# A change to a kernel

A Trainium2 kernel in raw Bass. Each change is traced through the code before it is run; then its result is given, and at the end why.

## The inputs

From the reference program:

~~~python
D_MODEL = 2048
BATCH = 1
SEQ = 512
DEPTH = 1
DEC_BATCH = 8
DEC_SEQ = 1
PAST_LEN = 4096
PAGE_SIZE = 128
D_HG = D_MODEL // 2
D_NSA = D_MODEL - D_HG
HG_DK = 128
HG_DV = 128
HG_HEADS = D_HG // HG_DK
HG_CHUNK = 32
NSA_DH = 64
NSA_HEADS = D_NSA // NSA_DH
NSA_KV_HEADS = 4
NSA_GROUP = NSA_HEADS // NSA_KV_HEADS
KV_DIM = NSA_KV_HEADS * NSA_DH
CMP_L = 32
CMP_D = 16
CMP_R = CMP_L // CMP_D
CMP_HID = 2 * NSA_DH
SLC_L = 64
N_SEL = 16
WINDOW = 512
SLC_QBLK = 16
WIN_QBLK = 128
D_IN = 4 * D_HG + 2 * D_NSA + 6 * KV_DIM + 3 * NSA_HEADS
ALPHA = (2.0 * DEPTH) ** 0.25
BETA = (8.0 * DEPTH) ** -0.25
LN_EPS = 1e-5
RMS_EPS = 1e-6
FORCED_SCORE = 1e4
kernel_name = 'hymba_hgrn2_nsa_decode_step'
_drawn_inputs = setup_inputs
def setup_inputs(seed: int = 0) -> dict:
    key = jax.random.key(seed)
    ks = jax.random.split(key, 16)
    nrm = jax.random.normal
    f32 = jnp.float32
    n_pages = PAST_LEN // PAGE_SIZE
    n_pool = (DEC_BATCH * n_pages * 5) // 4
    win_buf = min(WINDOW, PAST_LEN)
    x_prompt = nrm(ks[0], (BATCH, SEQ, D_MODEL), f32)
    x_sample = nrm(ks[1], (DEC_BATCH, DEC_SEQ, D_MODEL), f32)
    cache_kv = nrm(ks[2], (DEPTH, n_pool, PAGE_SIZE, 4, NSA_KV_HEADS, NSA_DH), f32)
    cache_win = nrm(ks[3], (DEPTH, DEC_BATCH, win_buf, 2, NSA_KV_HEADS, NSA_DH), f32)
    state_hgrn = 0.5 * nrm(ks[4], (DEPTH, DEC_BATCH, HG_HEADS, HG_DK, HG_DV), f32)
    page_table = jax.random.permutation(ks[5], n_pool)[:DEC_BATCH * n_pages].reshape(DEC_BATCH, n_pages).astype(jnp.int32)
    w_in = nrm(ks[6], (DEPTH, D_MODEL, D_IN), f32) * D_MODEL ** -0.5
    hg_lb = nrm(ks[7], (DEPTH + 1, D_HG), f32)
    hg_norm_g = 1.0 + 0.02 * nrm(ks[8], (DEPTH, D_HG), f32)
    cmp_w1 = nrm(ks[9], (DEPTH, 2, CMP_L, NSA_DH, CMP_HID), f32) * (CMP_L * NSA_DH) ** -0.5
    cmp_w2 = nrm(ks[10], (DEPTH, 2, CMP_HID, NSA_DH), f32) * CMP_HID ** -0.5
    cmp_pe = 0.5 * nrm(ks[11], (DEPTH, 2, CMP_L, NSA_DH), f32)
    w_out = nrm(ks[12], (DEPTH, D_MODEL, D_MODEL), f32) * (BETA * D_MODEL ** -0.5)
    ln_g = 1.0 + 0.02 * nrm(ks[13], (DEPTH, D_MODEL), f32)
    ln_b = 0.02 * nrm(ks[14], (DEPTH, D_MODEL), f32)
    return {'x_prompt': x_prompt, 'x_sample': x_sample, 'cache_kv': cache_kv, 'cache_win': cache_win,
            'state_hgrn': state_hgrn, 'page_table': page_table, 'w_in': w_in, 'hg_lb': hg_lb,
            'hg_norm_g': hg_norm_g, 'cmp_w1': cmp_w1, 'cmp_w2': cmp_w2, 'cmp_pe': cmp_pe,
            'w_out': w_out, 'ln_g': ln_g, 'ln_b': ln_b}
def setup_inputs(seed=0):
    import zlib
    import numpy as np
    out = dict(_drawn_inputs(seed))
    spreads = {}
    factors = {'cache_kv': 7.487, 'hg_norm_g': 8.0, 'ln_g': 2.755, 'ln_b': 2.788}
    for name, (base, spread) in spreads.items():
        noise = np.random.default_rng([zlib.crc32(name.encode()), seed]).standard_normal(out[name].shape)
        drawn = base * np.exp(spread * noise) if base else spread * noise
        out[name] = jnp.asarray(drawn.astype(out[name].dtype))
    for name, factor in factors.items():
        out[name] = (out[name] * factor).astype(out[name].dtype)
    return out
~~~

## The kernel

This version passes the check below. Parts that the changes do not touch are left out, as marked.

~~~python
from contextlib import ExitStack
import numpy as np
import concourse.bass as bass
from concourse import mybir
F32 = mybir.dt.float32
I32 = mybir.dt.int32
U32 = mybir.dt.uint32
ALU = mybir.AluOpType
ACT = mybir.ActivationFunctionType
AX_X = mybir.AxisListType.X
P = 128
D = 2048
KT = D // P
# ... lines 14 to 18 left out
HG = 8
# ... lines 20 to 80 left out
def _prompt_constants():
    c = np.zeros((P, L_N), np.float32)
    r = np.arange(P)
    for n, L in enumerate(LEVELS):
        s, t = r[:, None], r[None, :]
        c[:, L_LEV + n * P:L_LEV + (n + 1) * P] = (
            (s // (2 * L) == t // (2 * L)) & (s % (2 * L) < L) & (t % (2 * L) >= L))
    c[:, L_LEV + 7 * P:L_LEV + 8 * P] = np.eye(P)
    c[:, L_RST:L_RST + SEQ] = (np.arange(SEQ) % P != 0)
    for q in range(NQT):
        c[:, L_CM + 32 * q:L_CM + 32 * q + PCMP] = (
            np.arange(PCMP)[None, :] * CD + CL - 1 <= q * P + r[:, None])
    return c
def _semaphores(nc, ctx, prefix=""):
    made = []
    def release():
        nc.clear_and_free_semaphores(made)
        nc.all_engine_barrier()
    def sem(name):
        made.append(nc.alloc_semaphore(prefix + name))
        return made[-1]
    ctx.callback(release)
    return sem
class Leads:
    def __init__(self, *sems):
        self.sems = sems
    def give(self, eng):
        for s in self.sems:
            eng.sem_inc(s, 1)
    def after(self, eng, s, n):
        eng.wait_ge(s, n + any(s is x for x in self.sems))
def hgrn_phase(nc, io, keep):
    const, masks, oT = keep["const"], keep["masks"], keep["oT"]
    cst = lambda a, n: const[:, a:a + n]
    ident, ones = cst(C_ID, P), cst(C_ONE, P)
    with ExitStack() as ctx:
        sb = lambda name, shape, dt=F32: ctx.enter_context(nc.sbuf_tensor(name, shape, dt))
        ps = lambda name, shape: ctx.enter_context(nc.psum_tensor(name, shape, F32))
        sem = _semaphores(nc, ctx)
        xT, w = keep["xT"], keep["w"]
        raw = [sb(n, [P, T]) for n in ("hfT", "hiT", "hqT", "hgT")]
        hf, hi, hq, hg = raw
        lbin = sb("lbin", [P, 2, HG])
        lbx = sb("lbx", [P, 5, HG])
        normg = sb("normg", [P, HG])
        hp = sb("hp", [P, 4])
        en, ep = sb("en", [P, T]), sb("ep", [P, T])
        fT, kT = sb("fT", [P, T]), sb("kT", [P, T])
        logf, A = sb("logf", [P, SEQ]), sb("A", [P, SEQ])
        EA, kd = sb("EA", [P, SEQ]), sb("kd", [P, SEQ])
        qA = sb("qA", [P, SEQ])
        X = [sb(f"X{L}", [P, SEQ]) for L in LEVELS]
        Vn, kdn = sb("Vn", [P, NQT, P]), sb("kdn", [P, NQT, P])
        M, AT = sb("M", [P, NLEV, P]), sb("AT", [P, NQT, P])
        St = sb("St", [P, NQT, P])
        Sold, Snew = sb("Sold", [P, NB, P]), sb("Snew", [P, NB, P])
        vrow = sb("vrow", [NB, P])
        vB = sb("vB", [P, NB, P])
        osb, sq, rs, gg = sb("osb", [P, T]), sb("sq", [P, T]), sb("rs", [P, T]), sb("gg", [P, T])
        pj = [ps(f"pj{n}", [P, 2, 512]) for n in range(2)]
        lev = ps("lev", [P, NLEV, P])
        pO = ps("pO", [P, 512])
        pM = ps("pM", [P, NQT, P])
        x_in, par_in, pgp_in = [sem(f"x_in{a}") for a in range(8)], sem("par_in"), sem("pgp_in")
        w_first = [sem(f"w_first{a}") for a in range(3)]
        w_in = [sem("w_in0"), sem("w_in1")]
        proj, evac = sem("proj"), sem("evac")
        lb_m, lb_s, lb_e, lb_r = sem("lb_m"), sem("lb_s"), sem("lb_e"), sem("lb_r")
        hp_ready = sem("hp_ready")
        exps, fk, fk1, lf, scan = sem("exps"), sem("fk"), sem("fk1"), sem("lf"), sem("scan")
        dlev, elev, xlev = sem("dlev"), sem("elev"), sem("xlev")
        dlast, elast, kd_r, qa_r = sem("dlast"), sem("elast"), sem("kd_r"), sem("qa_r")
        v_t, v_e, s_t, s_e = sem("v_t"), sem("v_e"), sem("s_t"), sem("s_e")
        v_out, vb_in, kv_r, sf, snew = sem("v_out"), sem("vb_in"), sem("kv_r"), sem("sf"), sem("snew")
        kd_t, kd_e, ds = sem("kd_t"), sem("kd_e"), sem("ds")
        lv, mk, at, st = sem("lv"), sem("mk"), sem("at"), sem("st")
        gs, o_c = sem("gs"), sem("o_c")
        o_p, o_e, sqs, ms, lnm, rs_r = sem("o_p"), sem("o_e"), sem("sqs"), sem("ms"), sem("lnm"), sem("rs_r")
        eg, g1, g2, gg_r, nr, fin = sem("eg"), sem("g1"), sem("g2"), sem("gg_r"), sem("nr"), sem("fin")
        old_in, st_out, new_out = sem("old_in"), sem("st_out"), sem("new_out")
        leads = Leads(st, o_e, lnm, fk, fin, at, st_out, new_out, snew)
        after = leads.after
        block = ctx.enter_context(nc.Block())
        @block.gpsimd
        def _(pool):
            leads.give(pool)
        @block.sync
        def _(sp):
            for a in range(4):
                sp.dma_start(w[0][:, 4 * a:4 * a + 4], io["w_in"][0][:, 4 * a:4 * a + 4]).then_inc(
                    w_first[a] if a < 3 else w_in[0], 16)
                for k in (4 * a, 4 * a + 2):
                    sp.dma_start(xT[:, k:k + 2], io["xT"][:, k:k + 2]).then_inc(x_in[k // 2], 16)
            sp.dma_start(w[1], io["w_in"][1]).then_inc(w_in[1], 16)
            sp.dma_start(lbin[:], io["hg_lb"]).then_inc(par_in, 16)
            sp.dma_start(normg[:], io["norm_g"]).then_inc(par_in, 16)
            sp.dma_start(const[:], io["const"]).then_inc(par_in, 16)
            sp.dma_start(masks[:], io["masks"]).then_inc(par_in, 16)
            sp.dma_start(keep["pgp"][:], io["pages"].rearrange("o (c g) -> (o c) g", g=NPAGE // 2)).then_inc(pgp_in, 16)
            def load(h, js):
                for j in js:
                    after(sp, proj, 4 * h + j - 1)
                    sp.dma_start(w[j % 2], io["w_in"][bass.ds(4 * h + j, 1)]
                                 .rearrange("a p k e -> p (a k) e")).then_inc(w_in[j % 2], 16)
            def load_kept(s):
                after(sp, proj, 4 * HG + s - 1)
                sp.dma_start(w[s % 2], io["w_in"][4 * HG + KV0 + s]).then_inc(w_in[s % 2], 16)
            def states(h, last):
                after(sp, st, 4 * h + 4)
                sp.dma_start(io["hgrn_prompt"][bass.ds(h, 1)].rearrange("a k v -> k (a v)"),
                             St[:, 3, :]).then_inc(st_out, 16)
                after(sp, snew, h + 1)
                sp.dma_start(io["hgrn_sample"][:, bass.ds(h, 1)].rearrange("b a k v -> k (b a) v"),
                             Snew[:]).then_inc(new_out, 16)
                if not last:
                    load_state(h + 1)
            def load_state(h):
                sp.dma_start(Sold[:], io["state"][:, bass.ds(h, 1)]
                             .rearrange("b a k v -> k (b a) v")).then_inc(old_in, 16)
# ... lines 200 to 219 left out
        def _(pe):
            def project(h, j, first, end):
                b = j % 2
                entry = isinstance(h, int) and h == 0 and j == 0
                if first == 0:
                    if not entry:
                        after(pe, w_in[b], 32 * h + 16 * (j // 2 + 1))
                    if not (isinstance(h, int) and 4 * h + j < 2):
                        after(pe, evac, 4 * h + j - 1)
                for k in range(first, end):
                    if entry and k % 4 == 0:
                        after(pe, w_first[k // 4] if k < 12 else w_in[0], 16)
                    if entry and k % 2 == 0:
                        after(pe, x_in[k // 2], 16)
                    for a in range(2):
                        mm = nc.tensor.matmul(pj[b][:, a, 0:TH], w[b][:, k, :], xT[:, k, a * TH:(a + 1) * TH],
                                              start=(k == 0), stop=(k == KT - 1))
                if end == KT:
                    mm.then_inc(proj, 1)
# ... lines 239 to 273 left out
                    after(pe, at, 4 * h + c + 1)
                    nc.tensor.matmul(pO[:, cols], Vn[:, c, :], AT[:, c, :], start=True, stop=(c == 0))
                    if c:
                        after(pe, st, 4 * h + c)
                        after(pe, qa_r, h + 1)
                        nc.tensor.matmul(pO[:, cols], St[:, c - 1, :], qA[:, cols], start=False, stop=True)
                after(pe, st, 4 * h + 4)
                after(pe, snew, h + 1)
                for b in range(NB):
                    mm = nc.tensor.matmul(pM[:, 0, b:b + 1], Snew[:, b, :], hq[:, SEQ + b:SEQ + b + 1],
                                          start=True, stop=True)
                mm.then_inc(o_p, 1)
            def mean_squares(h):
                after(pe, sqs, h + 1)
                after(pe, mk, 4 * h + 4)
                nc.tensor.matmul(lev[:, 0:4, :], ones, sq[:, 0:SEQ], start=True, stop=True)
                nc.tensor.matmul(lev[:, 4, 0:NB], ones, sq[:, SEQ:T], start=True, stop=True).then_inc(ms, 1)
            for j in range(4):
                project(0, j, 0, KT)
            after(pe, par_in, 64)
            with pe.Fori(0, HG - 1) as i:
                project(i + 1, 0, 0, KT)
                turn_values(i)
                project(i + 1, 1, 0, 8)
                turn_decayed(i)
                project(i + 1, 1, 8, KT)
                state_terms(i)
                levels(i, 0)
                project(i + 1, 2, 0, 8)
                levels(i, 1)
                project(i + 1, 2, 8, 12)
                levels(i, 2)
                project(i + 1, 2, 12, KT)
                levels(i, 3)
                project(i + 1, 3, 0, 8)
                outputs(i)
                project(i + 1, 3, 8, KT)
                mean_squares(i)
            h = HG - 1
            project(HG, 0, 0, KT)
            turn_values(h)
            project(HG, 1, 0, 8)
            turn_decayed(h)
            project(HG, 1, 8, KT)
            state_terms(h)
            levels(h, 0)
            project(HG, 2, 0, 4)
            levels(h, 1)
            project(HG, 2, 4, 8)
            levels(h, 2)
            project(HG, 2, 8, 12)
            levels(h, 3)
            project(HG, 2, 12, KT)
            project(HG, 3, 0, 3)
            outputs(h)
# ... lines 329 to 334 stand in the diff
                after(act, proj, 4 * h + j + 1)
                if free:
                    after(act, *free)
                nc.scalar.activation(raw[j][:].rearrange("p (a t) -> p a t", a=2), pj[j % 2][:, :, 0:TH],
                                     ACT.Copy).then_inc(evac, 1)
            def keep_strip(j):
                after(act, proj, 4 * HG + j + 1)
                nc.scalar.activation(keep["old"][:, j].rearrange("p (a t) -> p a t", a=2), pj[j % 2][:, :, 0:TH],
                                     ACT.Copy).then_inc(evac, 1)
            def first(h):
                after(act, evac, 4 * h + 1)
                after(act, fk, h)
                nc.scalar.activation(en[:], hf[:], ACT.Sigmoid)
                nc.scalar.activation(ep[:], hf[:], ACT.Sigmoid, scale=-1.0).then_inc(exps, 1)
                after(act, evac, 4 * h + 4)
                after(act, fin, h)
                nc.scalar.activation(gg[:], hg[:], ACT.Sigmoid).then_inc(eg, 1)
                after(act, fk1, h + 1)
                nc.scalar.activation(logf[:], fT[:, 0:SEQ], ACT.Ln).then_inc(lf, 1)
                after(act, dlast, h + 1)
                nc.scalar.activation(EA[:], A[:], ACT.Exp)
                nc.scalar.activation(kd[:], kd[:], ACT.Exp).then_inc(elast, 1)
                for n in range(7):
                    after(act, dlev, 7 * h + n + 1)
                    nc.scalar.activation(X[n][:], X[n][:], ACT.Exp).then_inc(elev, 1)
            def values(h):
                after(act, v_t, h + 1)
                nc.scalar.activation(Vn[:], pM[:], ACT.Copy).then_inc(v_e, 1)
            def give_values(h):
                after(act, s_e, h + 1)
                nc.scalar.dma_start(io["v_rows"], vrow[:]).then_inc(v_out, 16)
            def take_values(h):
                after(act, v_out, 16 * h + 16)
                after(act, snew, h)
                nc.scalar.dma_start(vB[:], io["v_rows"].unsqueeze(0).to_broadcast([P, NB, P])).then_inc(vb_in, 16)
            def decayed(h):
                after(act, kd_t, h + 1)
                nc.scalar.activation(kdn[:], pM[:], ACT.Copy).then_inc(kd_e, 1)
            def norm(h):
                after(act, ms, h + 1)
                nc.scalar.activation(rs[:, 0:SEQ].rearrange("p (a b) -> p a b", a=4), lev[:, 0:4, :], ACT.Ln,
                                     scale=1.0 / P, bias=const[:, C_EPS:C_EPS + 1]).then_inc(lnm, 1)
                nc.scalar.activation(rs[:, SEQ:T], lev[:, 4, 0:NB], ACT.Ln,
                                     scale=1.0 / P, bias=const[:, C_EPS:C_EPS + 1]).then_inc(lnm, 1)
                after(act, lnm, 2 * h + 2)
                nc.scalar.activation(rs[:], rs[:], ACT.Exp, scale=-0.5).then_inc(rs_r, 1)
            after(act, lb_s, 1)
            nc.scalar.activation(lbx[:, 1:3, :], lbx[:, 1:3, :], ACT.Exp).then_inc(lb_e, 1)
            for j in range(4):
                empty(0, j)
            with act.Fori(0, HG - 1) as i:
                first(i)
                empty(i + 1, 0)
                values(i)
                decayed(i)
# ... lines 390 to 519 left out
    def end(self):
        assert self.k == self.n, self.k
def need(eng, sem, n):
    if n > 0:
        eng.wait_ge(sem, n)
def middle_phase(nc, io, keep):
    const, oT, gS, qS, ngS = (keep[n] for n in ("const", "oT", "gS", "qS", "ngS"))
    xT, w = keep["xT"], keep["w"]
    w1, w2v, hb = keep["w1"], keep["w2v"], keep["hb"]
    ident = const[:, C_ID:C_ID + P]
    STEPS, NU = 2 * G, 1 + 2 * NQT
    SLOTS, LAG_T, LAG_V = STEPS * NU + 3, 2, 3
    OWN = (STEPS - 1) * NU + 2
    HEAD = NKV + 2
    order = [4 * HG + KV0 + s for s in range(NKV)] + [4 * HG + BG0, 4 * HG]
    for i in range(STEPS):
        if i + 1 < STEPS:
            order.append(4 * HG + i + 1)
        order.append(4 * HG + NG0 + i)
    q_strip = lambda i: NKV + 1 if i == 0 else HEAD + 2 * (i - 1)
    ng_strip = lambda i: HEAD + 2 * i + (i + 1 < STEPS)
    share = {}
    for i in range(STEPS):
        if i + 1 < STEPS:
            parts = [(q_strip(i + 1), n) for n in (3, 3, 3, 3, 4)] + [(ng_strip(i), 4)] * 4
        else:
            parts = [(ng_strip(i), 2)] * 8
        done = {}
        for u, (s, n) in enumerate(parts):
            a = done.get(s, 0)
            share[i * NU + u] = (s, a, a + n)
            done[s] = a + n
    with ExitStack() as ctx:
        sb = lambda name, shape, dt=F32: ctx.enter_context(nc.sbuf_tensor(name, shape, dt))
        ps = lambda name, shape: ctx.enter_context(nc.psum_tensor(name, shape, F32))
        sem = _semaphores(nc, ctx, "m_")
        old = keep["old"]
        Kr = sb("Kr", [P, 4, T])
        NV = sb("NV", [P, NQT, NKV * P])
        kvn = sb("kv_new", [NB, NKV * P])
        PT = sb("PT", [P, 2, 2, 13 * P])
        q = [sb(f"mq{n}", [P, T]) for n in range(2)]
        ng = [sb(f"mng{n}", [P, T]) for n in range(2)]
        th = sb("th", [P, T])
        gN = sb("gN", [P, NQT, P])
        kcT, vc = sb("kcT_p", [P, 2, PCMP]), sb("vc_p", [32, KVH * DH])
        cs, cneg = sb("cs", [P, 2, NQT, 32]), sb("cneg", [P, NQT, 32])
        cmx, cden, crd = sb("cmx", [P, 2 * NQT]), sb("cden", [P, 2 * NQT]), sb("crd", [P, 2, NQT])
        pe_in = sb("pe_in", [P, 2, CL // 2])
        mx, nm = [sb(f"mx{n}", [P, 2]) for n in range(2)], [sb(f"nm{n}", [P, 2]) for n in range(2)]
        den, rd = [sb(f"den{n}", [P, 2]) for n in range(2)], [sb(f"rd{n}", [P, 2]) for n in range(4)]
        flat = old[:].rearrange("p s t -> p (s t)")
        Pb = [flat[:, n * 1024:(n + 1) * 1024].rearrange("p (a n) -> p a n", a=2) for n in range(3)]
        PTc = flat[0:32, 3072:4096].rearrange("p (a n) -> p a n", a=2)
        flat = PT[:].rearrange("p b a n -> p (b a n)")
        sg, hs = (flat[:, a:a + 8 * PCMP].rearrange("p (a h n) -> p a h n", a=2, h=KVH) for a in (2560, 2816))
        bgT = flat[:, 3072:3072 + T]
        XT = flat[:, 0:2 * (KVH + 1) * CD // 2 * PSUB].rearrange("p (a h j n) -> p a h j n", a=2, h=KVH + 1, j=CD // 2)
        pj = ps("mpj", [P, 2, 512])
        pS = [ps(f"mpS{n}", [P, 2, 512]) for n in range(2)]
        pT, pO = ps("mpT", [P, 512]), ps("mpO", [P, 512])
        w_in, par_in, proj, evac = [sem("w_in0"), sem("w_in1")], sem("par_in"), sem("proj"), sem("evac")
        turned, copied, new_c, bg_s = sem("turned"), sem("copied"), sem("new_c"), sem("bg_s")
        rows_out, new_out = sem("rows_out"), sem("new_out")
        xc, bias_r = sem("xc"), sem("bias_r")
        hid, hsig, hs_r, kct, kc_r = sem("hid"), sem("hsig"), sem("hs_r"), sem("kct"), sem("kc_r")
        s_p, m_d, m_x, nm_r, p_e = sem("s_p"), sem("m_d"), sem("m_x"), sem("nm_r"), sem("p_e")
        c_w, rd_a, rd_r, sc_r, sc_v, pt = (sem(n) for n in ("c_w", "rd_a", "rd_r", "sc_r", "sc_v", "pt"))
        pe_a, pe_v, pv, th_r, ng_r, fin = sem("pe_a"), sem("pe_v"), sem("pv"), sem("th_r"), sem("ng_r"), sem("fin")
        cn = sem("cn")
        pag_w, pag_t, pag_f, row_r, x_read = sem("pag_w"), sem("pag_t"), sem("pag_f"), sem("row_r"), sem("x_read")
        pagw, pagf = th[0:2 * NB, 0:P].rearrange("p (g s) -> p g s", g=NPAGE // 2), th[:, P:P + 2 * NB]
        row, X1 = keep["row"], keep["X1"]
        block = ctx.enter_context(nc.Block())
        def home(s):
            if s < NKV:
                kind, hp = divmod(s, 2)
                return (Kr[:, (kind - 2) + hp, :] if kind in (2, 4) else
                        old[:, {0: 0, 1: 2, 3: 4, 5: 6}[kind] + hp, :])
            if s == NKV:
                return bgT
            for i in range(STEPS):
                if s == q_strip(i):
                    return q[i % 2][:]
                if s == ng_strip(i):
                    return ng[i % 2][:]
        def bank(s):
            return pS[0] if s < HEAD and s % 2 else pj
        def before(s):
            return s - 2 if s <= HEAD else s - 1
        def unit(U):
            i, u = divmod(U, NU)
            hp, g = divmod(i, G)
            br, qt = (None, None) if u == 0 else divmod(u - 1, NQT)
            return i, hp, g, br, qt
        def blocks(br, par, qt):
            return PT[:, br, par].rearrange("p (b n) -> p b n", n=P)[:, qt:4 * qt + 1:3, :]
        @block.sync
        def _(sp):
            sp.dma_start(pe_in[:], io["pe"]).then_inc(par_in, 16)
            sp.dma_start(w1[:], io["w1"]).then_inc(par_in, 16)
            sp.dma_start(w2v[:], io["w2"]).then_inc(par_in, 16)
            def load(s):
                need(sp, proj, s - 1)
                sp.dma_start(w[s % 2], io["w_in"][order[s]]).then_inc(w_in[s % 2], 16)
            def rows(name, a, n):
                for c in range(NQT):
                    sp.dma_start(io[name][c * P:(c + 1) * P], NV[:, c, a:a + n]).then_inc(rows_out, 16)
            for s in range(6, len(order)):
                load(s)
                if s == 11:
                    sp.wait_ge(copied, 8)
                    rows("kv_prompt", 0, 1024)
                if s == 15:
                    sp.wait_ge(copied, 12)
                    rows("win_prompt", 1024, 512)
                    sp.wait_ge(new_c, 3)
# ... lines 637 to 641 left out
        def _(pe):
            def project(s, a, b):
                if a == 0:
                    need(pe, w_in[s % 2], 16 * (s // 2 - 2))
                    need(pe, evac, before(s) + 1)
                for k in range(a, b):
                    for n in range(2):
                        mm = nc.tensor.matmul(bank(s)[:, n, 0:TH], w[s % 2][:, k, :], xT[:, k, n * TH:(n + 1) * TH],
                                              start=(k == 0), stop=(k == KT - 1))
                if b == KT:
                    mm.then_inc(proj, 1)
                elif s == len(order) - 1:
                    mm.then_inc(x_read, 1)
            def page_rows():
                pe.wait_ge(pag_w, 1)
                nc.tensor.transpose(pS[1][:, 1, 400:400 + 2 * NB], pagw.rearrange("p g s -> p (g s)"),
                                    ident[0:2 * NB, 0:2 * NB]).then_inc(pag_t, 1)
            def turn(s):
                pe.wait_ge(evac, s + 1)
                need(pe, copied, s - 1)
                src, out = home(s), (pT, pO)[s % 2]
                for c in range(NQT):
                    mm = nc.tensor.transpose(out[:, c * P:(c + 1) * P], src[:, c * P:(c + 1) * P], ident)
                if s < NKV:
                    need(pe, new_c, s // 4)
                    mm = nc.tensor.transpose(pS[1][0:NB, 0, (s % 4) * P:(s % 4 + 1) * P], src[:, SEQ:T], ident)
                mm.then_inc(turned, 1)
# ... lines 669 to 689 left out
                mm.then_inc(kct, 1)
            def scores(U):
                i, hp, g, br, qt = unit(U)
                if br is None:
                    pe.wait_ge(evac, q_strip(i) + 1)
                    if U == 0:
                        pe.wait_ge(kc_r, 2)
                if U == 1:
                    pe.wait_ge(new_c, 3)
                need(pe, p_e, U - 1)
                for qr in range(NQT) if br is None else (qt,):
                    for par in range(2):
                        rows = slice(par * DH, (par + 1) * DH)
                        if br is None:
                            out, keys = pS[U % 2][:, par, 32 * qr:32 * qr + PCMP], kcT[rows, hp, :]
                        else:
                            n = (qt + 1) * P
                            out, keys = pS[U % 2][:, par, 0:n], Kr[rows, 2 * br + hp, 0:n]
                        mm = nc.tensor.matmul(out, q[i % 2][rows, qr * P:(qr + 1) * P], keys, start=True, stop=True)
                mm.then_inc(s_p, 1)
            def turn_weights(U, par):
                i, hp, g, br, qt = unit(U)
                if U < OWN:
                    pe.wait_ge(sc_r, 2 * U + par + 1)
                else:
                    pe.wait_ge(sc_v, 2 * (U - OWN) + par + 1)
                if U == 0 and par == 0:
                    pe.wait_ge(copied, NKV)
                    pe.wait_ge(bg_s, 1)
                if par == 0:
                    need(pe, pe_v, U)
                else:
                    pe.wait_ge(pe_a, U + 1)
                if br is None:
                    for qr in range(NQT):
                        mm = nc.tensor.transpose(pT[0:PCMP, qr * P:(qr + 1) * P], cs[:, par, qr, 0:PCMP], ident)
                else:
                    for c in range(qt + 1):
                        mm = nc.tensor.transpose(pT[:, c * P:(c + 1) * P], Pb[U % 3][:, par, c * P:(c + 1) * P], ident)
                mm.then_inc(pt, 1)
            def values(U):
                i, hp, g, br, qt = unit(U)
                pe.wait_ge(pe_a, U + 1)
                pe.wait_ge(pe_v, U + 1)
                if br is None:
                    need(pe, fin, i)
                    for par in range(2):
                        h = 2 * hp + par
                        mm = nc.tensor.matmul(pO[par * DH:(par + 1) * DH, :], vc[0:PCMP, h * DH:(h + 1) * DH],
                                              PTc[0:PCMP, par, :], start=True, stop=False)
                else:
                    for c in range(NQT):
                        for par in range(2):
                            a = ((2 * br + 3) * 2 + hp) * P + par * DH
                            mm = nc.tensor.matmul(pO[par * DH:(par + 1) * DH, c * P:SEQ], NV[:, c, a:a + DH],
# ... lines 745 to 763 stand in the diff
                s, a, b = share.get(t, (0, 0, 0))
                mid = (a + b + 1) // 2
                if mid > a:
                    project(s, a, mid)
                if 0 <= t - LAG_T < STEPS * NU:
                    turn_weights(t - LAG_T, 0)
                if b > mid:
                    project(s, mid, b)
                if 0 <= t - LAG_T < STEPS * NU:
                    turn_weights(t - LAG_T, 1)
                U = t - LAG_V
                if 0 <= U < STEPS * NU and U % NU in (0, NQT, 2 * NQT):
                    values(U)
        @block.scalar
        def _(act):
            def empty(s):
                act.wait_ge(proj, s + 1)
                for i in range(2, STEPS):
                    if s == q_strip(i):
                        act.wait_ge(s_p, NU * (i - 1))
                    if s == ng_strip(i):
                        act.wait_ge(fin, i - 1)
                nc.scalar.activation(home(s).rearrange("p (a t) -> p a t", a=2), bank(s)[:, :, 0:TH],
                                     ACT.Copy).then_inc(evac, 1)
            def gates():
                act.wait_ge(turned, NKV + 1)
                nc.scalar.activation(gN[:].rearrange("p c n -> p (c n)"), pT[:], ACT.Sigmoid).then_inc(bg_s, 1)
                act.wait_ge(evac, NKV + 1)
                for n in range(3):
                    nc.scalar.activation(gS[0:16, n, :], bgT[32 * n:32 * n + 16, SEQ:T], ACT.Sigmoid)
            def hidden():
                act.wait_ge(hid, 2)
                out = pS[1][:, 1, 0:320].rearrange("p (a h n) -> p a h n", a=2, h=KVH + 1)
                for kind in range(2):
                    nc.scalar.activation(sg[:, kind], out[:, kind, 0:KVH, 0:PCMP], ACT.Sigmoid,
                                         bias=hb[:, kind:kind + 1]).then_inc(hsig, 1)
            def exps(U):
                i, hp, g, br, qt = unit(U)
                act.wait_ge(nm_r, U + 1)
                if br is None:
                    nc.scalar.activation(cs[:], cs[:], ACT.Exp, scale=SCALE).then_inc(p_e, 1)
                    return
                need(act, pt, 2 * (U - 2))
                n = (qt + 1) * P
                for par in range(2):
                    ins = nc.scalar.activation(Pb[U % 3][:, par, 0:n], pS[U % 2][:, par, 0:n], ACT.Exp,
                                               bias=nm[U % 2][:, par:par + 1], scale=SCALE,
                                               accum_out=den[U % 2][:, par:par + 1])
                ins.then_inc(p_e, 1)
            def empty_weights(U):
                i, hp, g, br, qt = unit(U)
                act.wait_ge(pt, 2 * U + 1)
                need(act, pv, 3 * (i - 1) + (0 if br is None else br + 1) + 1)
                if br is None:
                    nc.scalar.activation(PTc[0:PCMP, 0, :], pT[0:PCMP, :], ACT.Copy).then_inc(pe_a, 1)
# ... lines 819 to 825 left out
            act.sem_inc(evac, 4)
# ... lines 827 to 832 left out
            for t in range(SLOTS):
# ... lines 834 to 838 left out
                if b == KT:
# ... lines 840 to 844 left out
        def _(pool):
# ... lines 846 to 870 left out
            def page(r):
                if r < CD - 1:
                    pool.wait_ge(x_read, r + 1)
                else:
                    pool.wait_ge(proj, len(order))
                pool.indirect_dma_start(
                    out=X1[:, r, :], out_offset=None, in_=pairs,
                    in_offset=bass.IndirectOffsetOnAxis(ap=row[:, 1, r:r + 1], axis=0)).then_inc(keep["x_in1"][r // 8], 16)
# ... lines 879 to 887 left out
        def _(v):
            V = nc.vector
            cm = keep["masks"][:, L_CM:L_CM + NQT * 32].rearrange("p (q n) -> p q n", q=NQT)
# ... lines 891 to 986 left out
            V.tensor_copy(pagw, keep["pgp"][:].unsqueeze(2).to_broadcast(
                [2 * NB, NPAGE // 2, P // (NPAGE // 2)])).then_inc(pag_w, 1)
            for s in range(NKV):
# ... lines 990 to 998 left out
                if s == 5:
                    V.tensor_copy(keep["ksS"][:], Kr[:, 0:2, SEQ:T])
# ... lines 1001 to 1020 left out
def decode_output_phase(nc, io, keep):
    const, oT, gS, qS, ngS = (keep[n] for n in ("const", "oT", "gS", "qS", "ngS"))
    w1, w2v, hb = (keep[n] for n in ("w1", "w2v", "hb"))
# ... lines 1024 to 1033 left out
    with ExitStack() as ctx:
        sb = lambda name, shape, dt=F32: ctx.enter_context(nc.sbuf_tensor(name, shape, dt))
        ps = lambda name, shape: ctx.enter_context(nc.psum_tensor(name, shape, F32))
        sem = _semaphores(nc, ctx, "d_")
        X = [sb("Xr0", [P, CD, 2 * KVH * DH]), keep["X1"]]
# ... lines 1039 to 1061 left out
        row = keep["row"]
        pages = pg[0:KVH, 0:NB * NPAGE].bitcast(I32)
        tb = [ps(f"dtb{n}", [P, 512]) for n in range(2)]
        pH = [ps(f"dpH{n}", [P, 512]) for n in range(2)]
        pK, pO = ps("dpK", [P, 512]), ps("dpO", [P, 512])
        pS = ps("dpS", [P, 1024])
# ... lines 1068 to 1079 left out
        x_in = [[sem("x_in0a"), sem("x_in0b")], keep["x_in1"]]
# ... lines 1081 to 1096 left out
        block = ctx.enter_context(nc.Block())
# ... lines 1098 to 1146 left out
        def program(eng, do):
            for p, g in PASSES:
                for n in range(NS):
                    do["product"](p, g, n)
                    then = following(p, g)
                    if n < 8 and then:
                        do["turn"](*then, n)
# ... lines 1154 to 1255 left out
        def _(pe):
# ... lines 1257 to 1260 left out
            def turn(g, b, u):
                k, half = g % 2, half_of(g)
                a, hp, jg = u % 2, u // 2 % 2, u // 4
                if u % 4 == 0:
                    pe.wait_ge(x_in[half][jg], 128 * b + 128)
                bank = free((g, b, u))
                for j in range(4):
                    mm = nc.tensor.transpose(tb[bank][:, j * P:(j + 1) * P],
                                             X[half][:, 2 * (4 * jg + j) + a, (2 * k + hp) * P:(2 * k + hp + 1) * P],
                                             ident)
                mm.then_inc(tr[bank], 1)
# ... lines 1272 to 1293 left out
            def output(i, k):
# ... lines 1295 to 1301 left out
                mm = nc.tensor.matmul(pH[i % 2][:], oT[:, k, t * P:(t + 1) * P], wo[c % 2][:, k, :],
                                      start=(k == 0), stop=(k == KT - 1))
                if k == KT - 1:
                    mm.then_inc(mm_r, 1)
            def output_rows(i):
# ... lines 1307 to 1309 left out
                for k in range(KT):
                    q = k % NQ4
                    mm = nc.tensor.matmul(pS[32 * q:32 * q + NB, 0:512], oT[:, k, SEQ:T], wo[n][:, k, :],
                                          start=(k < NQ4), stop=(k >= KT - NQ4))
# ... lines 1314 to 1440 left out
            for u in range(8):
                turn(0, 0, u)
            nc.tensor.matmul(pH[1][0:RS, 0:3 * NB], const[0:R, C_SEL:C_SEL + RS], gS[:].rearrange("p n b -> p (n b)"),
                             start=True, stop=True).then_inc(gp, 1)
            program(pe, {
                "product": product, "turn": turn, "end": lambda p, g: None, "second": second, "scores": scores,
# ... lines 1447 to 1451 left out
            for i in range(2 * NQT + 1, 4 * NQT):
# ... lines 1453 to 1459 left out
                for k in range(KT):
# ... lines 1461 to 1498 left out
        def _(act):
# ... lines 1500 to 1534 left out
            program(act, {
                "product": lambda p, g, n: None, "turn": lambda g, b, u: empty(nc.scalar, g, b, u), "end": end,
# ... lines 1537 to 1547 left out
        def _(v):
# ... lines 1549 to 1594 left out
            def turned(b):
# ... lines 1596 to 1600 left out
                v.sem_inc(ev[bank], 1)
# ... lines 1602 to 1640 left out
            def quarter(q, empty_quarter):
                def do(b):
# ... lines 1643 to 1646 left out
                    else:
# ... lines 1648 to 1650 left out
                        V.tensor_copy(KgT[:, :, NSLC - 1:NSLC], keep["ksS"][:, :, b:b + 1]).then_inc(kn_r, 1)
# ... lines 1652 to 1666 left out
            def chosen_turned(b):
# ... lines 1668 to 1672 left out
                v.sem_inc(ev[bank], 1)
            def newest_turned(b):
# ... lines 1675 to 1678 left out
                v.sem_inc(ev[bank], 1)
# ... lines 1680 to 1697 left out
            def done(b):
# ... lines 1699 to 1708 left out
                v.sem_inc(ev[bank], 1)
# ... lines 1710 to 1747 left out
            r3 = rb[:].rearrange("p b (g a) -> p (b g) a", a=2)
            for a in range(2):
                ins = V.tensor_scalar(r3[:, :, a:a + 1], pages.unsqueeze(2), float(PAGE), float(SL * a),
                                      ALU.mult, ALU.add)
            ins.then_inc(rb_r, 1)
            v.wait_ge(rb_r, 1)
            v.wait_ge(seam, 2)
            v.wait_ge(init, 7)
            program(v, {
                "product": lambda p, g, n: None, "turn": lambda g, b, u: empty(V, g, b, u), "end": end,
                "second": second, "queries": queries, "scores": scores, "weights": weights, "turned": turned,
                "sums": sums, "first": first, "values": values, "acc": weigh, "slots": slots, "bases": bases,
                "rows": rows, "SCORES": chosen_scores, "WSCORES": newest_scores, "TURNED": chosen_turned,
                "WTURNED": newest_turned, "SCALE": chosen_scaled,
                "WSCALE": newest_scaled, "SUM": add_up, "DONE": done, **quarters()})
            v.wait_ge(gb_in, 16)
            for i in range(2 * NQT + 1, 3 * NQT):
                add(i)
            add_rows(0)
            for t in range(2):
                add(3 * NQT + t)
                norm(t, t, P)
            add_rows(1)
            add(3 * NQT + 2)
            norm(2, 2, P)
            add_rows(2)
            add_rows(3)
            norm(3, NQT, NB)
            add(3 * NQT + 3)
            norm(4, 3, P)
def build(nc, io):
    with ExitStack() as ctx:
        def tile(stack, name, shape, dt=F32):
            keep[name] = stack.enter_context(nc.sbuf_tensor(name, shape, dt))
            return keep[name]
        keep = {}
        io["v_rows"] = nc.dram_tensor("v_rows", (NB, P), F32, kind="Internal").ap()
        tile(ctx, "const", [P, C_N])
        tile(ctx, "oT", [P, KT, T])
        tile(ctx, "gS", [16, 3, NB])
        tile(ctx, "qS", [P, NQ, NB])
        tile(ctx, "ngS", [P, NG, NB])
        tile(ctx, "w1", [P, 2, CL // 2, 2 * DH])
        tile(ctx, "w2v", [P, 2, DH])
        tile(ctx, "hb", [P, 2])
        tile(ctx, "pgp", [2 * NB, NPAGE // 2], I32)
        tile(ctx, "row", [P, 2 * NB, CD], I32)
        tile(ctx, "ksS", [P, 2, NB])
        tile(ctx, "xT", [P, KT, T])
        keep["X1"] = keep["xT"][:].rearrange("p k t -> p (k t)")[:, 0:CD * 2 * KVH * DH].rearrange(
            "p (r e) -> p r e", r=CD)
        keep["x_in1"] = [nc.alloc_semaphore(f"x_in1_kept{n}") for n in range(2)]
        ctx.callback(lambda: nc.clear_and_free_semaphores(keep["x_in1"]))
        with ExitStack() as early:
            tile(early, "masks", [P, L_N])
            strips = tile(early, "strips", [P, 2, KT, P])
            keep["w"] = [strips[:, n] for n in range(2)]
            tile(early, "old", [P, 8, T])
            hgrn_phase(nc, io, keep)
            middle_phase(nc, io, keep)
        decode_output_phase(nc, io, keep)
def _columns():
    d = np.arange(P)
    hq0, hf0, hi0, hg0, nq0 = (n * HG * P for n in range(5))
    kv0 = nq0 + KVH * G * DH
    bg0 = kv0 + 6 * KVH * DH
    ng0 = bg0 + NW
    strips = [c + h * P + d for h in range(HG) for c in (hf0, hi0, hq0, hg0)]
    own = [((2 * hp + d // DH) * G + g) * DH + d % DH for hp in range(2) for g in range(G)]
    strips += [nq0 + o for o in own]
    strips += [kv0 + s * P + d for s in range(NKV)]
    strips += [ng0 + o for o in own]
    strips.append(np.where(d % 32 < KVH * G, np.minimum(bg0 + d // 32 * KVH * G + d % 32, bg0 + NW - 1), -1))
    return strips, own
def kernel(x_prompt, x_sample, cache_kv, cache_win, state_hgrn, page_table, w_in, hg_lb, hg_norm_g,
           cmp_w1, cmp_w2, cmp_pe, w_out, ln_g, ln_b):
    import concourse.bacc as bacc
    from concourse.bass_utils import run_bass_kernel_spmd
    f = lambda a: np.asarray(a)
    x = np.concatenate([f(x_prompt)[0], f(x_sample)[:, 0]], 0)
    strips, own = _columns()
    wi = f(w_in)[0].reshape(KT, P, -1)
    wi = np.concatenate([wi, np.zeros((KT, P, 1), np.float32)], 2)
    ws = np.stack([wi[:, :, s].transpose(1, 0, 2) for s in strips])
    rows = np.concatenate([np.arange(HG * P)] + [HG * P + o for o in own])
    wo = f(w_out)[0][rows].reshape(KT, P, 4, 512).transpose(2, 1, 0, 3)
    arrays = {
        "const": _constants(),
        "masks": _prompt_constants(),
        "xT": x.T.reshape(KT, P, T).transpose(1, 0, 2),
        "x": x,
        "w_in": ws,
        "hg_lb": f(hg_lb).reshape(2, HG, P).transpose(2, 0, 1),
        "norm_g": f(hg_norm_g)[0].reshape(HG, P).T,
        "state": f(state_hgrn)[0],
        "cache": f(cache_kv)[0].reshape(-1, PAGE, 4 * KVH * DH),
        "win": f(cache_win)[0].reshape(NB, WIN, 2 * KVH * DH),
        "pages": f(page_table).reshape(1, NB * NPAGE),
        "w1": f(cmp_w1)[0].reshape(2, CL // 2, 2 * DH, 2 * DH).transpose(2, 0, 1, 3),
        "w2": f(cmp_w2)[0].transpose(1, 0, 2),
        "pe": f(cmp_pe)[0].reshape(2, CL // 2, 2 * DH).transpose(2, 0, 1),
        "w_out": wo,
        "ln": np.concatenate([f(ln_g), f(ln_b)], 0),
    }
    outs = {
        "y": (T, D), "kv_prompt": (SEQ, 4 * KVH * DH), "win_prompt": (SEQ, 2 * KVH * DH),
        "hgrn_prompt": (HG, P, P), "kv_sample": (NB, 4 * KVH * DH), "win_sample": (NB, WIN, 2 * KVH * DH),
        "hgrn_sample": (NB, HG, P, P),
    }
    nc = bacc.Bacc("TRN2", target_bir_lowering=False, num_devices=1)
    arrays = {n: np.ascontiguousarray(a) for n, a in arrays.items()}
    io = {n: nc.dram_tensor("d_" + n, a.shape, mybir.dt.from_np(a.dtype), kind="ExternalInput").ap()
          for n, a in arrays.items()}
    io |= {n: nc.dram_tensor("d_" + n, s, F32, kind="ExternalOutput").ap() for n, s in outs.items()}
    io["new_rows"] = nc.dram_tensor("new_rows", (NB, 6 * KVH * DH), F32, kind="Internal").ap()
    build(nc, io)
# ... lines 1864 to 1870 left out
~~~

## The check

Each version is built for the chip and then run in the instruction-level simulator with its race detector on. The run must end, and the outputs must be finite and agree with the reference within bounds. A version can fail by a data race, a semaphore race, a deadlock, NaN or inf, wrong values, a read of memory that it has not written, or a refusal by the build. The simulator fills memory that was never written with NaN and refuses most reads of bytes that still belong to an earlier tile.

## Change 1, to the kernel above

~~~diff
--- before.py
+++ after.py
@@ -329,6 +329,7 @@
             project(HG, 3, 3, 8)
             mean_squares(h)
             project(HG, 3, 8, KT)
+            project(HG + 1, 0, 0, KT)
         @block.scalar
         def _(act):
             def empty(h, j, free=None):
@@ -745,19 +746,20 @@
                                                   PT[:, br, par, 4 * c * P:(3 * c + 4) * P],
                                                   start=False, stop=(br == 1 and c == NQT - 1))
                 mm.then_inc(pv, 1)
-            pe.sem_inc(proj, 4)
+            pe.sem_inc(proj, 5)
+            page_rows()
+            for k in range(3):
+                turn(k)
             for s in range(4, HEAD):
-                project(s, 0, KT // 2)
-                if s == 4:
-                    page_rows()
-                    for k in range(3):
-                        turn(k)
+                if s > 4:
+                    project(s, 0, KT // 2)
                 turn(s - 1)
                 if s in (7, 8):
                     hidden(s - 7)
                 if s == 10:
                     compressed()
-                project(s, KT // 2, KT)
+                if s > 4:
+                    project(s, KT // 2, KT)
             for t in range(SLOTS):
                 if t < STEPS * NU:
                     scores(t)
~~~

### Trace

1. The diff, hunk by hunk.
   - Hunk 1, end of the PE block in `hgrn_phase`: adds `project(HG + 1, 0, 0, KT)`. It touches that phase's `pj[0]`, `w[0]`, `xT`, and semaphores `w_in[0]`, `evac` and `proj`.
   - Hunk 2a, PE block in `middle_phase`: `pe.sem_inc(proj, 4)` becomes 5.
   - Hunk 2b: `page_rows()` and `turn(0..2)` move ahead of the loop. They write `pS[1]`, `pT`, `pO`, and use semaphores `pag_w`, `pag_t`, `evac`, `turned` and `copied`.
   - Hunk 2c: for s = 4 both halves of `project` are skipped, so strip 4 has no matmul in this phase. It touches the middle phase's `pj`, `w[0]`, `xT`, and semaphores `evac` and `proj`.

2. Weights for the added call. With h = 9 and j = 0, b = 0 and `entry` is False. The wait is `after(pe, w_in[b], 32 * h + 16 * (j // 2 + 1))` = 304. Loads into `w[0]` number two per head for eight heads. The first is counted once on `w_in[0]`, because its other three parts go to `w_first`. That gives 256. `load_kept(0)` makes 272, `load_kept(2)` 288 and `load_kept(4)` 304. Is `load_kept(4)` issued in this phase? Its call is left out, but the middle phase starts at `for s in range(6, len(order))` and its strip-4 wait was `16 * (4 // 2 - 2)` = 0, so strips 4 and 5 are loaded before it. The load waits for `proj` at 32 + 4 - 1 = 35, which is `project(HG, 2, ...)` complete, the last earlier reader of `w[0]`. The wait of 304 can be met, and no cycle forms.

3. Does the strip match? `load_kept` reads `io["w_in"][4 * HG + KV0 + s]`, and `order[4]` is `4 * HG + KV0 + 4`. It is the same strip, multiplied with the same `xT`. The arithmetic is right.

4. Is `pj[0]` free? The wait is `after(pe, evac, 4 * h + j - 1)` = 35. Evacuations are 32 from `empty` plus 4 from `keep_strip`, and number 35 is strip 34, the previous occupant of `pj[0]`. The new group begins with `start=(k == 0)` on each bank and writes 260 columns in each of two banks, one group per bank. `keep_strip(3)` reads `pj[1]`, which is other banks. No PSUM collision appears, and the wait closes the overwrite question.

5. The added `mm.then_inc(proj, 1)` takes the early `proj` to 37, and no printed line waits for 37. Could it cross the clear in `release`? The block is entered after the release callback, so it exits first. What the block's exit drains is not printed. The original already leaves `evac` 36 with no printed waiter, though that does not prove the ordering. This stays a possible doubt and not a finding.

6. Middle phase, `proj`. Five at the start stands for strips 0 to 4. `load(6)` needs `proj` 5 and overwrites `w[0]`. Its former reader is the strip-4 product in the earlier phase, ahead of the phase boundary. `load(7)` needs 6, which now comes from `project(5, ...)`. `project(6, ...)` needs `w_in[0]` at 16, the first middle load, and `evac` at `before(6) + 1` = 5, so strip 4 must be emptied. The last strip's count, `len(order)`, still agrees: 5 plus one for each s from 5.

7. Moved turns. `turn(0)`, `turn(1)` and `turn(2)` wait for `evac` 1, 2 and 3, which `act.sem_inc(evac, 4)` gives. `need(pe, copied, s - 1)` is 1 only for `turn(2)`. `page_rows` waits for `pag_w` from VectorE. None of these needs strip 4's product. `turn(3)` in the s = 4 trip needs `copied` 2, from turns 0 and 1. The vector lines in between are left out, but the relative order of `page_rows` and the turns is unchanged. `page_rows` writes `pS[1]` columns 400 to 415 of its second half, and the turns write `pT`, `pO` and the first half of `pS[1]`. Strip 4 used none of these, so the move closes.

8. Who writes the product that the middle phase empties for strip 4? ScalarE's `empty(s)` does `act.wait_ge(proj, s + 1)` = 5, then `nc.scalar.activation(home(s)..., bank(s)[:, :, 0:TH], ACT.Copy)`. With `act.sem_inc(evac, 4)` unchanged, strip 4 must still be emptied here: step 6 needs `evac` 5 and `turn(4)` also needs `evac` 5. `bank(4)`: s < HEAD is true but 4 % 2 is 0, so the result is `pj`, which here is `ps("mpj", [P, 2, 512])`.

9. What has been written to `mpj` before that read? In the middle phase `project` writes it for even s below HEAD and for later strips. Its first writer used to be `project(4, ...)`. Now s = 4 is skipped, s = 5 goes to `pS[0]`, and `project(6, ...)` waits for `evac` 5, which comes only after the strip-4 read. So no instruction of this phase writes `mpj` before that read.

10. Do the physical bytes agree? Early `pj[0]` is the first PSUM tensor of its phase, [P, 2, 512] fp32 = 4 KiB per partition = two banks. `mpj` is the first PSUM tensor of the next, with the same shape. If allocation restarts at the bottom, they share two banks, and on the chip the sums would still be there: the Trainium skill's PSUM page says that nothing resets data, even between NEFFs. The values would survive.

11. Correction to the comfort of step 10: the check does not judge by bytes alone. The early tensors are entered with `ctx.enter_context(nc.psum_tensor(...))` inside `with ExitStack() as ctx` and freed when `hgrn_phase` returns. `mpj` is a new allocation. The check refuses most reads of bytes that still belong to an earlier tile. The bytes read through `mpj` were written as `pj0`, and never under the new name. Other data crossing this boundary (`xT`, `w`, `old`, `pgp`) is allocated in `build` and passed through `keep`; the PSUM pair is not. Were the two placed differently, the read would meet other stale or unwritten bytes. Either way it is a read without a write of its own.

12. Could anything stop the run earlier? The hgrn addition completes by steps 2 to 4. Operands of the new matmul are SBUF inputs and a PSUM output of at most 512 columns per bank, the same form as the other strips, and no new space is taken. The `proj` wait of 5 is met by the `sem_inc`, so the read in step 8 is reached rather than blocked.

13. Ranking. The read of `mpj` by `empty(4)` happens on every schedule, before any write of that tensor. The unwaited `proj` increment of step 5 is only a possibility. If the simulator let PSUM contents pass from one tensor to another at the same address, the values would be right and the version would pass; that is the main way this forecast could fail. The expected first failure is a refused read of another tile's data in the middle phase, at strip 4's evacuation.

Verdict before the run: it reads memory that it has not written, or goes out of bounds (chance of passing: 24 in 100).

### Result

The version read memory that it had not written, or went out of bounds.

~~~text
RuntimeError: Attempt to read data for psum tensor mpj (id: 6) accessed memory that's potentially conflicting with
  - pj0 (line 118, 
~~~

## Trying a fix

Step 11 found it: `mpj` (id 6) is read, and `pj0` owns the written bytes; line 118 is the early `ps` lambda. The message is cut after `pj0`. One tensor must span both phases: `early` fits, because it closes before the decode phase allocates its PSUM.

~~~diff
--- before.py
+++ after.py
@@ -138,5 +138,5 @@
         vB = sb("vB", [P, NB, P])
         osb, sq, rs, gg = sb("osb", [P, T]), sb("sq", [P, T]), sb("rs", [P, T]), sb("gg", [P, T])
-        pj = [ps(f"pj{n}", [P, 2, 512]) for n in range(2)]
+        pj = [keep["pj0"], ps("pj1", [P, 2, 512])]
         lev = ps("lev", [P, NLEV, P])
         pO = ps("pO", [P, 512])
@@ -577,5 +577,5 @@
         bgT = flat[:, 3072:3072 + T]
         XT = flat[:, 0:2 * (KVH + 1) * CD // 2 * PSUB].rearrange("p (a h j n) -> p a h j n", a=2, h=KVH + 1, j=CD // 2)
-        pj = ps("mpj", [P, 2, 512])
+        pj = keep["pj0"]
         pS = [ps(f"mpS{n}", [P, 2, 512]) for n in range(2)]
         pT, pO = ps("mpT", [P, 512]), ps("mpO", [P, 512])
@@ -1806,4 +1806,5 @@
             keep["w"] = [strips[:, n] for n in range(2)]
             tile(early, "old", [P, 8, T])
+            keep["pj0"] = early.enter_context(nc.psum_tensor("pj0", [P, 2, 512], F32))
             hgrn_phase(nc, io, keep)
             middle_phase(nc, io, keep)
~~~

`empty(4)` now reads the tensor that the added product wrote. `project(6, ...)` overwrites it only after `evac` 5. The kept pair replaces two banks in each phase: the middle phase still takes eight, and the decode phase gets all eight back. The remaining risk is the boundary: the early `proj` of 37 has no printed waiter, and the left-out exit must order that increment before the clear. Chance of passing: 83 in 100.

The patched version passed the check.

The run confirms that one tensor held from `project(HG + 1, 0, 0, KT)` to `empty(4)` passes, and that `proj` at 37 with no printed waiter is accepted. It does not show what the left-out block exit orders, and the patched version was not run on a chip. The patch removes the mismatch that the check reports and keeps every line of the change. It alters no matmul, copy or wait: if both tensors had the same two banks, as the message suggests, the chip does the same work as before and only the check is quieted. What the patch adds is that writer and reader share the banks by declaration, and no longer by the luck of placement. It gives up only the pair's freedom to be reallocated between the two phases.

## Why change 1 failed

The rule that decides the case is the stated check's: it refuses most reads of bytes that still belong to an earlier tile. Before the change, `project(4, ...)` wrote `mpj` in the middle phase itself and raised `proj` to 5 before `empty(4)` could read.

On a chip the failing version would likely read the right sums (not run), if the phase boundary orders the matmuls before the read; the Block exit is not printed.

The trace in hindsight. The forecast was right, and by the real cause. Steps 8, 9 and 11 decided it and hold. The counts hold too: 304 on `w_in[0]`, 35 for `evac`, 37 on the early `proj`, and 16 and 5 for strip 6.

Step 2 inferred the left-out `load_kept(4)` call; the patched version keeps the same 304 wait and ran to its end. Step 5's unwaited increment to 37 also stands in the patched version, which the check accepted; for a chip that stays open. Step 10's guess at placement is supported by the message. Step 13's doubt about the simulator is settled for this case: the check refused the value carried from one tensor to the other.

To carry over. When a change moves the write of an on-chip value into an earlier phase but leaves its reader in the next, check that one tensor, allocated for the whole span from the write to the read, holds it. Equal size and position do not satisfy this check.
